# A change to a kernel

A Trainium2 kernel in raw Bass. Each change is traced through the code before it is run; then its result is given, and at the end why.

## The inputs

From the reference program:

~~~python
D_MODEL = 1024
BATCH = 1
SEQ = 1024
DEPTH = 2
ATTN_WIDTH = D_MODEL // 2
CONV_CHANNELS = D_MODEL - ATTN_WIDTH
V_HEAD_DIM = 64
N_HEADS = ATTN_WIDTH // V_HEAD_DIM
QK_NOPE_DIM = 64
QK_ROPE_DIM = 32
QK_HEAD_DIM = QK_NOPE_DIM + QK_ROPE_DIM
Q_LORA_RANK = 384
KV_LORA_RANK = 256
CONV_GROUPS = 8
CONV_KERNEL = 3
D_FF = 4 * D_MODEL
PLE_DIM = 256
ROPE_THETA = 10000.0
Q_BLOCK = 128
EPS = 1e-6
IN_SPLITS = (Q_LORA_RANK, KV_LORA_RANK, QK_ROPE_DIM, CONV_CHANNELS, CONV_CHANNELS, CONV_CHANNELS)
IN_WIDTH = sum(IN_SPLITS)
kernel_name = "hybrid_mla_shortconv_sandwich_encoder"
_drawn_inputs = setup_inputs
def setup_inputs(seed: int = 0) -> dict:
    key = jax.random.key(seed)
    ks = jax.random.split(key, 24)
    f32 = jnp.float32
    def w(k, shape, fan_in):
        return jax.random.normal(k, shape, f32) * (fan_in ** -0.5)
    def gain(k, dim):
        return 1.0 + 0.02 * jax.random.normal(k, (DEPTH, dim), f32)
    return {
        "x": jax.random.normal(ks[0], (BATCH, SEQ, D_MODEL), f32),
        "p": jax.random.normal(ks[1], (DEPTH, BATCH, SEQ, PLE_DIM), f32),
        "g_pre_mix": gain(ks[2], D_MODEL),
        "w_in": w(ks[3], (DEPTH, D_MODEL, IN_WIDTH), D_MODEL),
        "g_q_a": gain(ks[4], Q_LORA_RANK),
        "w_q_b": w(ks[5], (DEPTH, Q_LORA_RANK, N_HEADS * QK_HEAD_DIM), Q_LORA_RANK),
        "g_kv_a": gain(ks[6], KV_LORA_RANK),
        "w_kv_b": w(ks[7], (DEPTH, KV_LORA_RANK, N_HEADS * (QK_NOPE_DIM + V_HEAD_DIM)), KV_LORA_RANK),
        "w_conv": w(ks[8], (DEPTH, CONV_KERNEL, CONV_CHANNELS), CONV_KERNEL),
        "g_attn_out": gain(ks[9], ATTN_WIDTH),
        "g_conv_out": gain(ks[10], CONV_CHANNELS),
        "w_out": w(ks[11], (DEPTH, ATTN_WIDTH + CONV_CHANNELS, D_MODEL), ATTN_WIDTH + CONV_CHANNELS),
        "g_post_mix": gain(ks[12], D_MODEL),
        "g_pre_mlp": gain(ks[13], D_MODEL),
        "w_mlp_up": w(ks[14], (DEPTH, D_MODEL, D_FF), D_MODEL),
        "w_mlp_down": w(ks[15], (DEPTH, D_FF, D_MODEL), D_FF),
        "g_post_mlp": gain(ks[16], D_MODEL),
        "g_pre_ple": gain(ks[17], D_MODEL),
        "w_ple_gate": w(ks[18], (DEPTH, D_MODEL, D_MODEL), D_MODEL),
        "w_ple_proj": w(ks[19], (DEPTH, PLE_DIM, D_MODEL), PLE_DIM),
        "g_post_ple": gain(ks[20], D_MODEL),
    }
def setup_inputs(seed=0):
    import zlib
    import numpy as np
    out = dict(_drawn_inputs(seed))
    spreads = {}
    factors = {'g_q_a': 5.512,
     'g_kv_a': 3.125,
     'g_attn_out': 4.783,
     'g_conv_out': 5.129,
     'g_post_mix': 3.526,
     'g_pre_mlp': 3.687,
     'g_post_mlp': 4.165,
     'g_pre_ple': 8.0,
     'g_post_ple': 4.534}
    for name, (base, spread) in spreads.items():
        noise = np.random.default_rng([zlib.crc32(name.encode()), seed]).standard_normal(out[name].shape)
        drawn = base * np.exp(spread * noise) if base else spread * noise
        out[name] = __import__('jax').numpy.asarray(drawn.astype(out[name].dtype))
    for name, factor in factors.items():
        out[name] = (out[name] * factor).astype(out[name].dtype)
    return out
~~~

## The kernel

This version passes the check below. Parts that the changes do not touch are left out, as marked.

~~~python
import math
from contextlib import ExitStack
import concourse.bass as bass
import numpy as np
from concourse import mybir
DEPTH, SEQ, D = 2, 1024, 1024
P = 128
HALF = 512
DC = D // P
HEADS, NOPE, ROPE, V_DIM = 8, 64, 32, 64
QK = NOPE + ROPE
Q_RANK, KV_RANK = 384, 256
# ... lines 13 to 17 left out
UNIT = 1024
SLOTS = 4
RAW = 2
PAIRS = HEADS // 2
IN_UNITS = QC + KVC + 1 + 3 * (CONV // P)
# ... lines 23 to 25 left out
E_UNITS = 2
GATE_UNITS = DC
O_AT = IN_UNITS
M_AT = O_AT + OUT_UNITS
E_AT = M_AT + MLP_UNITS
G_AT = E_AT + E_UNITS
UNITS = G_AT + GATE_UNITS
# ... lines 33 to 35 left out
STEPS = SEQ // P
MIX_STORED = 16 * 2 * (CONV // P + 2 * HEADS)
IN_KIND = ([("q", c) for c in range(QC)] + [("kv", c) for c in range(KVC)]
           + [(k, j) for j in range(3) for k in ("C", "u", "B")] + [("kr", 0), ("C", 3), ("u", 3), ("B", 3)])
# ... lines 40 to 46 stand in the diff
    return sum(IN_KIND[u][0] in kinds for u, _ in IN_OUTS[:n])
CHUNKS = CONV // P
MULT_AT = [15, 22, 29, 35]
# ... lines 50 to 56 left out
LORA = [range(QC), range(QC, QC + KVC)]
AHEAD = [("pre", -1, t, c) for t in range(2) for c in range(DC)]
OUT_TAIL = [("out", n) for n in range(13)] + [("factor", 0)] + [("pre", 0, 0, c) for c in range(3)]
# ... lines 60 to 71 stand in the diff
    return (AHEAD if e in AHEAD else SQUARES).index(e)
def sum_number(e):
    where = AHEAD if e in AHEAD else SQUARES
    return sum(not is_first(o) for o in where[:where.index(e)])
SUMS = sum(not is_first(e) for e in SQUARES)
# ... lines 77 to 79 left out
G_POST = [13, 29, 45]
# ... lines 81 to 83 left out
G_ALL = 81
def encoder(nc, x_in, w_units, w_head, p_in, gains, table, consts, out):
# ... lines 86 to 89 left out
    def sb(name, shape, dt, where=ctx):
        return where.enter_context(nc.sbuf_tensor(name, shape, dt))
    def sem(name):
        return ctx.enter_context(nc.semaphore(name))
    def dram(name, shape, dt):
        return nc.dram_tensor(name, shape, dt, kind="Internal").ap()
    def hs(t):
        return slice(t * HALF, (t + 1) * HALF)
    with ctx:
# ... lines 99 to 102 left out
        hh = sb("hh", [P, DC, SEQ], f32r)
        hl = sb("hl", [P, DC, SEQ], f32r)
        rpre = sb("rpre", [P, 2, HALF], f32)
        sq = sb("sq", [P, 2, HALF], f32)
        accy = sb("accy", [P, 2, HALF], f32)
        xacc = sb("xacc", [P, HALF], f32)
        tmp = sb("tmp", [P, HALF], f32)
        gv = sb("gv", [P, G_ALL], f32)
        cst = sb("cst", [P, 5, P], f32)
        eps = sb("eps", [P, 1], f32)
        carry = sb("carry", [P, 1], f32)
        mx = sb("mx", [P, 2], f32)
        nm = sb("nm", [P, 2], f32)
# ... lines 116 to 124 stand in the diff
                uu = sb("uu", [P, SEQ + 2], f32, inp)
                bb = sb("bb", [P, 2, SEQ], f32, inp)
                cv = sb("cv", [P, SEQ], f32, inp)
                cvs = sb("cvs", [P, 2, HALF], f32, inp)
                cvr = sb("cvr", [P, 2, HALF], f32, inp)
# ... lines 130 to 133 left out
            vl = sb("vl", [P, 8, 3 * V_DIM], f32r, att)
            pr = sb("pr", [P, 2, SEQ], f32, att)
            pth = sb("pth", [P, 2, 8, 256], f32r, att)
            ptl = sb("ptl", [P, 2, 8, 256], f32r, att)
# ... lines 138 to 147 stand in the diff
        const_in = sem("const_in")
        eps_set = sem("eps_set")
        gains_in = sem("gains_in")
        tab_in = sem("tab_in")
        w_in = [sem(f"w_in{i}") for i in range(RAW)]
        w_hi = sem("w_hi")
        w_lo = sem("w_lo")
# ... lines 155 to 162 stand in the diff
        pre_lo = sem("pre_lo")
        pre_stat = sem("pre_stat")
        pre_ln = sem("pre_ln")
# ... lines 166 to 168 left out
        post_r = sem("post_r")
        post_mul = sem("post_mul")
        x_new = sem("x_new")
# ... lines 172 to 182 left out
        pads = sem("pads")
# ... lines 184 to 231 left out
        mix_copy = sem("mix_copy")
# ... lines 233 to 239 left out
        f_zero = sem("f_zero")
        e_out = sem("e_out")
        e_copy = sem("e_copy")
        gate_out = sem("gate_out")
        gate_z = sem("gate_z")
        gate_s = sem("gate_s")
        gate_y = sem("gate_y")
        NORMS = 3
        def pre_at(L, k):
            return L * NORMS + (k + 1)
        def post_at(L, k):
            return L * NORMS + k
        def last_read(L, w, g=0):
# ... lines 253 to 263 left out
        def slot_free(L, w, g=0):
# ... lines 265 to 272 left out
            return last_read(L, w - SLOTS)
        gatt = gv[:, G_ATT:G_ATT + PAIRS]
        def head_unit(a, h_or_l):
            ring, held = ((wh, hh), (wl, hl))[h_or_l]
# ... lines 277 to 282 stand in the diff
            return square_number(e) + 1 + (0 if L is None else L * len(SQUARES) + len(AHEAD))
        def sum_at(L, e):
            return sum_number(e) + 1 + (0 if L is None else L * SUMS + SUMS_AHEAD)
        def sum_of(e):
            kind, k, t, c = e
# ... lines 288 to 296 left out
        def _(sp):
            def load(L, w, g=0):
                sp.wait_ge(w_lo, L * UNITS + g * 4 + w + 1)
                sp.dma_start(raw[:, w % RAW, :],
                             w_units[bass.ds(L, 1), bass.ds(g * 4 + w, 1), :, :].rearrange("a b p n -> p (a b n)")
                             ).then_inc(w_in[w % RAW], 16)
# ... lines 303 to 322 stand in the diff
                load_head(0)
                def store_conv(j):
                    sp.wait_ge(cv_lo, L * 8 + 2 * j + 2)
# ... lines 326 to 332 stand in the diff
                load_head(1)
                store_conv(2)
                store_conv(3)
                def store_attention(j, a, t):
                    sp.wait_ge(o_lo, L * 2 * HEADS + j * 4 + a * 2 + t + 2)
# ... lines 338 to 354 left out
                def load_mix(c, done):
                    sp.dma_start(hh[:, c, :].bitcast(f32), mix_hi[c]).then_inc(done, 16)
                    sp.dma_start(hl[:, c, :].bitcast(f32), mix_lo[c]).then_inc(done, 16)
                sp.wait_ge(q_out, (L + 1) * 2 * HEADS)
                sp.wait_ge(mix_stored, L * MIX_STORED + MIX_STORED - 96)
# ... lines 360 to 364 left out
                sp.wait_ge(s_out, (L + 1) * HEADS * STEPS)
                for c in (5, 6):
                    load_mix(c, mix_in)
                load(L, O_AT + SLOTS)
                store_attention(PAIRS - 1, 1, 0)
                store_attention(PAIRS - 1, 1, 1)
# ... lines 371 to 377 stand in the diff
                    for i in range(4):
                        load(L, M_AT + i, g)
                load_stage(L, HEADS, p_in[bass.ds(L, 1), 0, :, :].rearrange("a p n -> p (a n)"))
# ... lines 381 to 392 stand in the diff
            def split_product(dst, ah, al, bh, bl, start, stop):
                nc.tensor.matmul(dst, ah, bh, start=start, stop=False)
# ... lines 395 to 409 left out
            def unit_ready(L, w, g=0):
                pe.wait_ge(w_lo, L * UNITS + g * 4 + w + 1 + RAW)
            def pre_stats(L, k, t):
                if k == -1:
                    pe.wait_ge(summed, L * SUMS + SUMS_AHEAD - (1 - t) * (DC - 1))
                else:
                    pe.wait_ge(summed, sum_at(L, last_of("pre", k, t)))
                if t == 1:
                    pe.wait_ge(pre_ln, pre_at(L, k) * 2 + 1)
                nc.tensor.matmul(ps[:, 7, :], ones, (xacc, tmp)[t][:, :], start=True, stop=True).then_inc(pre_stat, 1)
            def post_stats(L, k, t):
                pe.wait_ge(summed, sum_at(L, last_of("post", k, t)))
                if t == 1:
                    pe.wait_ge(post_ln, post_at(L, k) * 2 + 1)
# ... lines 424 to 430 stand in the diff
                    pe.wait_ge(cv_sq, L * 8 + 2 * j + t + 1)
                    if j:
                        pe.wait_ge(cv_ln, L * 8 + 2 * j + t - 1)
                    nc.tensor.matmul(ps[:, 4 + t, :], blocks, cvs[:, t, :], start=True, stop=True).then_inc(cv_stat, 1)
                def lora_stat(i):
# ... lines 436 to 438 left out
                    nc.tensor.matmul(ps[:, 6, :], ones, accy[:, i % 2, :], start=True, stop=True).then_inc(lr_stat, 1)
                for n in range(len(IN_OUTS) + 1):
                    if n < len(IN_OUTS):
# ... lines 442 to 444 left out
                        if n >= 4:
                            kind = IN_KIND[IN_OUTS[n - 4][0]][0]
                            if kind in BY_ACT:
                                pe.wait_ge(in_act, L * 16 + outputs_of(BY_ACT, n - 3))
# ... lines 449 to 453 left out
                        unit_output(n % 4, u % SLOTS, t, ready).then_inc(in_out, 1)
# ... lines 455 to 616 left out
                def down(g, t, banks=4, first=False, between={}):
                    pe.wait_ge(up_lo, L * 4 * GROUPS + g * 4 + 2 * t + 2)
                    for m in range(DC):
# ... lines 620 to 626 left out
                        two_tiles(4 + m % banks, (M_AT + 2 + m // 4) % SLOTS, m, t).then_inc(down_out, 1)
                        if m in between:
                            between[m]()
                R = pre_at(L, 0)
# ... lines 631 to 633 left out
                pe.wait_ge(pre_ln, R * 2 + 2)
# ... lines 635 to 641 left out
                def embed(t, ms):
                    for m in ms:
# ... lines 644 to 646 left out
                        if n in (8, 9):
                            pe.wait_ge(gate_z, L * 16 + n - 7)
                        elif n >= 4:
                            pe.wait_ge(e_copy, L * 16 + n - 3)
                        two_tiles(m % 4, (E_AT + m // 4) % SLOTS, m, t).then_inc(e_out, 1)
                def gate(n):
# ... lines 653 to 656 left out
                    if n < 2:
                        pe.wait_ge(e_copy, L * 16 + 5 + n)
                    elif n < 4:
                        pe.wait_ge(e_copy, L * 16 + 13 + n - 2)
                    elif n < 6:
                        pe.wait_ge(gate_z, L * 16 + n - 1)
                    elif n < 8:
                        pe.wait_ge(e_copy, L * 16 + 9 + n)
                    else:
                        pe.wait_ge(gate_z, L * 16 + n - 3)
                    ready = pre_ready(pre_at(L, 1), t) if n in (0, 2) else None
                    unit_output(bank, (G_AT + m) % SLOTS, t, ready).then_inc(gate_out, 1)
# ... lines 669 to 674 left out
                gate(1)
                embed(1, range(8))
                gate(2)
# ... lines 678 to 684 stand in the diff
        def _(act):
            def table_of_exp_and_ln():
                nc.scalar.add_instruction(mybir.InstLoadActFuncSet(
                    name=nc.get_next_instruction_name(), act_func_set_id=6, ins=[], outs=[],
                    engine=mybir.EngineType.Activation))
            def copy(dst, src, **more):
                return nc.scalar.activation(dst, src, ACT.Copy, **more)
            def split_unit(L, w, g=0):
                act.wait_ge(w_in[w % RAW], (L * (UNITS // RAW) + g * (4 // RAW) + w // RAW) * 16 + 16)
                if w >= SLOTS:
                    act.wait_ge(*slot_free(L, w, g))
                copy(wh[:, w % SLOTS, :, :].rearrange("p k m -> p (k m)"), raw[:, w % RAW, :]).then_inc(w_hi, 1)
            def split_stage(L, k, dst):
                act.wait_ge(stage_in, (L * STAGES + k) * 16 + 16)
                copy(dst, stage[:, 0:dst.shape[1]]).then_inc(stage_hi, 1)
            def square(L, e, src):
                k = sum_number(e)
                if is_first(e):
                    dst = sum_of(e)
                else:
                    if L is not None or k >= 2:
                        act.wait_ge(summed, sum_at(L, e) - 2)
                    dst = sq[:, k % 2, :]
                nc.scalar.activation(dst, src, ACT.Square).then_inc(squared, 1)
            def split_head(L, h, a):
                split_stage(L, h, head_unit(a, 0).rearrange("p k m -> p (k m)"))
            def factor(dst, bank, width, stat, ln, r, count, bias=eps, part=slice(None)):
                act.wait_ge(stat, count)
                more = {} if bias is None else {"bias": bias[:, :]}
                nc.scalar.activation(dst, ps[part, bank, :], ACT.Ln, scale=1.0 / width, **more).then_inc(ln, 1)
                act.wait_ge(ln, count)
                nc.scalar.activation(dst, dst, ACT.Exp, scale=-0.5).then_inc(r, 1)
            def pre_factor(L, k, t):
                factor(rpre[:, t, :], 7, D, pre_stat, pre_ln, pre_r, pre_at(L, k) * 2 + t + 1)
            def post_factor(L, k, t):
# ... lines 720 to 744 stand in the diff
                            act.wait_ge(u_raw, L * 8 + 2 * (j - 1) + t + 1)
                        copy(cc[:, hs(t)], ps[:, n % 4, :]).then_inc(in_act, 1)
                    if kind == "B":
# ... lines 748 to 750 left out
                        copy(bb[:, j % 2, hs(t)], ps[:, n % 4, :]).then_inc(in_act, 1)
                    if n == 4:
                        factor(rpre[:, 1, :], 7, D, pre_stat, pre_ln, pre_r, pre_at(L, -1) * 2 + 2)
                    if kind == "kr":
                        act.wait_ge(kr_f, L * 2 + t + 1)
                        for a in range(2):
                            copy(kh[NOPE:P, a, hs(t)], kr[NOPE:P, :]).then_inc(kr_hi, 1)
# ... lines 758 to 769 left out
                    for j in range(CHUNKS):
# ... lines 771 to 777 left out
                        if CY_AT[j] + 1 == n and j < CHUNKS - 1:
                            if j:
                                act.wait_ge(mix_stored, L * MIX_STORED + 32 * j)
                            for t2 in range(2):
                                act.wait_ge(cv_y, L * 8 + 2 * j + t2 + 1)
                                copy(cyh[:, hs(t2)], cv[:, hs(t2)]).then_inc(cv_hi, 1)
                    if t == 1 and u + SLOTS < IN_UNITS:
                        split_unit(L, u + SLOTS)
                    if n == 31:
                        act.wait_ge(*last_read(L, IN_UNITS - SLOTS))
                        split_head(L, 0, 0)
                def latents(cs):
                    for c in cs:
                        copy(hh[:, c, :], zr[:, c, :]).then_inc(lr_hi, 1)
                def keys_and_values(h, a, t, bank):
                    H = L * HEADS + h
                    act.wait_ge(kv_out, H * 2 + t + 1)
                    copy(accy[:, t, :], ps[:, bank, :]).then_inc(v_f, 1)
                    copy(kh[0:NOPE, a, hs(t)], ps[0:NOPE, bank, :]).then_inc(k_hi, 1)
                def queries(h, a, t, bank):
                    act.wait_ge(q_f, (L * HEADS + h) * 2 + t + 1)
                    copy(hh[:, HA + a, hs(t)], (tmp, xacc)[t][:, :]).then_inc(q_hi, 1)
                def values_by_token(h, a, t, bank):
                    act.wait_ge(v_out, L * HEADS + h + 1)
                    copy(vh[:, :, 2 * a * V_DIM:(2 * a + 1) * V_DIM],
                         ps[:, bank, :].rearrange("p (c d) -> p c d", c=STEPS)).then_inc(v_hi, 1)
# ... lines 804 to 879 left out
                for t in range(2):
                    act.wait_ge(cv_y, L * 8 + 6 + t + 1)
                    copy(cyh[:, hs(t)], cv[:, hs(t)]).then_inc(cv_hi, 1)
# ... lines 883 to 897 left out
                for e in OUT_TAIL:
                    if e[0] == "out":
                        m, t = OUT_OUTS[e[1]]
# ... lines 901 to 909 stand in the diff
                        post_factor(L, 0, e[1])
                    else:
                        pre_chunk(L, *e[1:])
                        if e == ("pre", 0, 1, 3):
                            pre_factor(L, 0, 0)
                def hidden(g, t):
                    for i in range(2):
                        k = L * 4 * GROUPS + g * 4 + 2 * t + i
                        act.wait_ge(up_v, k + 1)
                        nc.scalar.activation(gh[:, i, hs(t)], accy[:, 1, :], ACT.Square).then_inc(up_hi, 1)
                        nc.scalar.activation(accy[:, 0, :], accy[:, 1, :], ACT.Square).then_inc(up_sq, 1)
# ... lines 921 to 930 left out
                    hidden(g, 1)
                    split_two(g + 1, 0)
# ... lines 933 to 939 stand in the diff
                post_factor(L, 1, 0)
# ... lines 941 to 956 stand in the diff
                post_factor(L, 1, 1)
                for c in range(DC):
                    pre_chunk(L, 1, 1, c)
                pre_factor(L, 1, 0)
                gates(0)
                gates(1)
                for c in range(DC):
                    embedding(1, c)
                split_unit(L, G_AT + 2)
# ... lines 966 to 978 stand in the diff
            def low(dst, whole, high):
                return V.tensor_tensor(dst, whole, high.bitcast(f32), ALU.subtract)
            def split_unit(L, w, g=0):
                dve.wait_ge(w_hi, L * UNITS + g * 4 + w + 1)
                low(wl[:, w % SLOTS, :, :].rearrange("p k m -> p (k m)"), raw[:, w % RAW, :],
                    wh[:, w % SLOTS, :, :].rearrange("p k m -> p (k m)")).then_inc(w_lo, 1)
# ... lines 985 to 988 left out
                split_stage(L, h, head_unit(a, 1).rearrange("p k m -> p (k m)"), head_unit(a, 0).rearrange("p k m -> p (k m)"))
            def pre_low(L, k, t, c):
# ... lines 991 to 1030 stand in the diff
                        dve.wait_ge(cv_lo, L * 8 + 2 * j)
                    w = [gv[:, G_TAP + 3 * j + k:G_TAP + 3 * j + k + 1] for k in range(3)]
                    V.tensor_scalar(cv[:, :], uu[:, 1:SEQ + 1], w[1], None, ALU.mult).then_inc(tap, 1)
                    for i, k in ((1, 0), (2, 2)):
                        dve.wait_ge(tap, L * 12 + 3 * j + i)
                        V.scalar_tensor_tensor(cv[:, :], uu[:, k:SEQ + k], w[k], cv[:, :], ALU.mult, ALU.add).then_inc(tap, 1)
                def conv_gate(j):
                    dve.wait_ge(tap, L * 12 + 3 * j + 3)
                    dve.wait_ge(in_act, L * 16 + outputs_of(BY_ACT, IN_OUTS.index((IN_KIND.index(("B", j)), 1)) + 1))
                    V.tensor_tensor(cv[:, :], cv[:, :], bb[:, j % 2, :], ALU.mult).then_inc(cv_raw, 1)
                def conv_norm(j):
                    for t in range(2):
                        dve.wait_ge(cv_r, L * 8 + 2 * j + t + 1)
                        V.scalar_tensor_tensor(cv[:, hs(t)], cv[:, hs(t)], gv[:, G_CONV + j:G_CONV + j + 1],
                                               cvr[:, t, :], ALU.mult, ALU.mult).then_inc(cv_y, 1)
# ... lines 1046 to 1048 left out
                        low(cyl[:, hs(t)], cv[:, hs(t)], cyh[:, hs(t)]).then_inc(cv_lo, 1)
                for n in range(len(IN_OUTS)):
                    u, t = IN_OUTS[n]
# ... lines 1052 to 1058 stand in the diff
                        V.tensor_tensor(zr[:, j + (QC if kind == "kv" else 0), hs(t)], src, rpre[:, t, :], ALU.mult).then_inc(in_dve, 1)
                    if kind == "u":
                        dve.wait_ge(in_act, L * 16 + outputs_of(BY_ACT, n))
                        V.tensor_tensor(uu[:, 1 + t * HALF:1 + (t + 1) * HALF], src, cc[:, hs(t)], ALU.mult).then_inc(u_raw, 1)
                    if kind == "kr":
# ... lines 1064 to 1068 left out
                        V.tensor_tensor(kr[one, :], ps[one, n % 4, :], tab[one, hs(t)], ALU.mult).then_inc(kr_cos, 1)
                        dve.wait_ge(kr_cos, L * 2 + t + 1)
                        V.tensor_tensor(kr[QK:P, :], kr[one, :], sq[one, 0, :], ALU.add).then_inc(kr_sum, 1)
                        dve.wait_ge(kr_sum, L * 2 + t + 1)
                        V.tensor_tensor(kr[one, :], kr[one, :], sq[one, 0, :], ALU.add).then_inc(in_dve, 1)
                        dve.wait_ge(in_dve, L * 12 + outputs_of(BY_DVE, n + 1))
                        V.tensor_tensor(kr[both, :], kr[both, :], rpre[both, t, :], ALU.mult).then_inc(kr_f, 1)
                        for a in range(2):
                            dve.wait_ge(kr_hi, L * 4 + 2 * t + a + 1)
                            low(kl[both, a, hs(t)], kr[both, :], kh[both, a, hs(t)]).then_inc(kr_lo, 1)
                    for i in range(4):
                        if LY_AT[i] == n:
                            dve.wait_ge(lr_r, L * 4 + i + 1)
                            for c in LORA[i % 2]:
                                z = zr[:, c, hs(i // 2)]
                                V.scalar_tensor_tensor(z, z, gv[:, G_Q + c:G_Q + c + 1], accy[:, i % 2, :],
                                                       ALU.mult, ALU.mult).then_inc(lr_y, 1)
# ... lines 1086 to 1098 left out
                def latents(cs):
                    for c in cs:
                        dve.wait_ge(lr_hi, L * 5 + (3, 4, 0, 1, 2).index(c) + 1)
                        low(hl[:, c, :], zr[:, c, :], hh[:, c, :]).then_inc(lr_lo, 1)
                def keys_and_values(h, a, t, bank):
                    dve.wait_ge(k_hi, (L * HEADS + h) * 2 + t + 1)
                    low(kl[0:NOPE, a, hs(t)], ps[0:NOPE, bank, :], kh[0:NOPE, a, hs(t)]).then_inc(k_lo, 1)
                def queries(h, a, t, bank):
                    dve.wait_ge(q_out, (L * HEADS + h) * 2 + t + 1)
                    V.tensor_tensor((tmp, xacc)[t][:, :], ps[:, bank, :], tab[:, hs(t)], ALU.mult).then_inc(q_f, 1)
                def low_of_queries(h, a, t):
                    dve.wait_ge(q_hi, (L * HEADS + h) * 2 + t + 1)
                    low(hl[:, HA + a, hs(t)], (tmp, xacc)[t][:, :], hh[:, HA + a, hs(t)]).then_inc(q_lo, 1)
                def values_by_token(h, a, t, bank):
                    at = (slice(None), slice(None), slice(2 * a * V_DIM, (2 * a + 1) * V_DIM))
                    dve.wait_ge(v_hi, L * HEADS + h + 1)
                    low(vl[at], ps[:, bank, :].rearrange("p (c d) -> p c d", c=STEPS), vh[at]).then_inc(v_lo, 1)
# ... lines 1116 to 1193 left out
                output(HEADS - 1, 1, 0, PAIRS - 1)
                low_of_output(HEADS - 1, 1, 0)
                output(HEADS - 1, 1, 1, PAIRS - 1)
# ... lines 1197 to 1203 stand in the diff
                        k = L * 4 * GROUPS + g * 4 + 2 * t + i
                        dve.wait_ge(up_out, k + 1)
                        V.scalar_tensor_tensor(accy[:, 1, :], ps[:, 2 * t + i, :], 0.0, rpre[:, t, :], ALU.max, ALU.mult).then_inc(up_v, 1)
                        dve.wait_ge(up_sq, k + 1)
                        low(gl[:, i, hs(t)], accy[:, 0, :], gh[:, i, hs(t)]).then_inc(up_lo, 1)
# ... lines 1209 to 1215 stand in the diff
                        split_unit(L, M_AT + at + i, g)
                dve.wait_ge(pre_r, pre_at(L, 0) * 2 + 1)
                hidden(0, 0)
                dve.wait_ge(pre_r, pre_at(L, 0) * 2 + 2)
                hidden(0, 1)
                split_two(1, 0)
                dve.wait_ge(f_zero, L * 2 + 2)
# ... lines 1223 to 1236 left out
                def gates(n):
                    m, t = GATE_OUTS[n]
                    if n in (0, 2):
                        dve.wait_ge(pre_r, pre_at(L, 1) * 2 + t + 1)
# ... lines 1241 to 1261 stand in the diff
                acc = sum_of(e)
                pool.wait_ge(squared, square_at(L, e))
                if L is not None or sum_number(e):
                    pool.wait_ge(summed, sum_at(L, e) - 1)
                nc.gpsimd.tensor_tensor(acc, acc, sq[:, sum_number(e) % 2, :], ALU.add).then_inc(summed, 1)
            pool.wait_ge(eps_set, 1)
            for e in AHEAD:
# ... lines 1269 to 1277 stand in the diff
                    u, t = IN_OUTS[n]
                    kind, j = IN_KIND[u]
                    if kind == "u":
# ... lines 1281 to 1283 left out
                        nc.gpsimd.tensor_tensor(piece, piece, rpre[:, t, :], ALU.mult).then_inc(u_once, 1)
                        pool.wait_ge(u_once, k)
                        nc.gpsimd.tensor_tensor(piece, piece, rpre[:, t, :], ALU.mult).then_inc(u_done, 1)
                    for j in range(CHUNKS):
                        if MULT_AT[j] == n:
                            pool.wait_ge(cv_raw, L * 4 + j + 1)
                            for t2 in range(2):
                                nc.gpsimd.tensor_tensor(cv[:, hs(t2)], cv[:, hs(t2)], rpre[:, t2, :], ALU.mult).then_inc(cv_done, 1)
# ... lines 1292 to 1299 left out
                for e in SQUARES:
# ... lines 1301 to 1303 left out
                        add_square(L, e)
                    if e[:2] == ("pre", 0) and e[3] == DC - 1:
# ... lines 1306 to 1312 stand in the diff
    a = {k: np.ascontiguousarray(v) for k, v in inputs.items()}
    def tiles(w, rows, cols):
        return np.stack([w[:, r:r + P][:, :, cols] for r in rows], axis=2)
# ... lines 1316 to 1320 left out
    units = []
    for kind, c in IN_KIND:
# ... lines 1323 to 1327 left out
        units.append(tiles(a["w_in"], k_all, cols))
    for m in range(DC):
        units.append(tiles(a["w_out"], k_all, m * P + np.arange(P)))
    for g in range(GROUPS):
        for i in range(2):
            units.append(tiles(a["w_mlp_up"], k_all, (2 * g + i) * P + np.arange(P)))
        for h in range(2):
            units.append(np.concatenate([tiles(a["w_mlp_down"], (2 * g * P, (2 * g + 1) * P), m * P + np.arange(P))
                                         for m in range(4 * h, 4 * h + 4)], axis=2))
    for h in range(2):
        units.append(np.concatenate([tiles(a["w_ple_proj"], (0, P), m * P + np.arange(P))
# ... lines 1339 to 1345 stand in the diff
        rope = h * QK + NOPE + np.arange(ROPE)
        q = tiles(a["w_q_b"], range(0, Q_RANK, P), np.concatenate([nope, rope, rope[swap]]))
        kv = tiles(a["w_kv_b"], range(0, KV_RANK, P), h * (NOPE + V_DIM) + np.arange(NOPE + V_DIM))
        heads.append(np.concatenate([q, kv], axis=2))
# ... lines 1350 to 1354 left out
    gains = np.ascontiguousarray(np.concatenate(
# ... lines 1356 to 1383 left out
~~~

## The check

Each version is built for the chip and then run in the instruction-level simulator with its race detector on. The run must end, and the outputs must be finite and agree with the reference within bounds. A version can fail by a data race, a semaphore race, a deadlock, NaN or inf, wrong values, a read of memory that it has not written, or a refusal by the build. The simulator fills memory that was never written with NaN and refuses most reads of bytes that still belong to an earlier tile.

## Change 1, to the kernel above

~~~diff
--- before.py
+++ after.py
@@ -40,7 +40,7 @@
 IN_BLOCKS = [list(range(a, min(a + SLOTS, IN_UNITS))) for a in range(0, IN_UNITS, SLOTS)]
 IN_OUTS = [(u, t) for b in IN_BLOCKS for t in range(2) for u in b]
 OUT_OUTS = [(m, t) for b in (range(4), range(4, 8)) for t in range(2) for m in b]
-GATE_OUTS = [(m, t) for b in ((0, 1), (2, 3, 4, 5), (6, 7)) for t in range(2) for m in b]
+GATE_OUTS = [(m, t) for b in ((0, 1), (2, 3), (4, 5, 6, 7)) for t in range(2) for m in b]
 BY_ACT = ("C", "B")
 BY_DVE = ("q", "kv", "kr")
 def outputs_of(kinds, n):
@@ -60,12 +60,15 @@
 OUT_TAIL += [("out", 13)] + [("pre", 0, 0, c) for c in range(3, 6)] + [("out", 14)]
 OUT_TAIL += [("pre", 0, 0, c) for c in range(6, 8)] + [("out", 15), ("factor", 1)]
 OUT_TAIL += [("pre", 0, 1, c) for c in range(8)]
+GATE_TAIL = [("gate", n) for n in range(13)] + [("factor", 0)]
+for n, c in ((13, 0), (14, 2), (15, 4)):
+    GATE_TAIL += [("pre", 2, 0, c), ("pre", 2, 0, c + 1), ("gate", n)]
+GATE_TAIL += [("pre", 2, 0, 6), ("pre", 2, 0, 7), ("factor", 1)] + [("pre", 2, 1, c) for c in range(DC)]
 SQUARES = [("lora", i, 0, c) for i in range(4) for c in LORA[i % 2]]
 SQUARES += [e if e[0] == "pre" else ("post", 0) + OUT_OUTS[e[1]][::-1] for e in OUT_TAIL if e[0] != "factor"]
 SQUARES += [("post", 1, t, c) for t in range(2) for c in range(DC)]
 SQUARES += [("pre", 1, t, c) for t in range(2) for c in range(DC)]
-SQUARES += [("post", 2, t, m) for m, t in GATE_OUTS]
-SQUARES += [("pre", 2, t, c) for t in range(2) for c in range(DC)]
+SQUARES += [e if e[0] == "pre" else ("post", 2) + GATE_OUTS[e[1]][::-1] for e in GATE_TAIL if e[0] != "factor"]
 def is_first(e):
     return e[3] == (QC if e[0] == "lora" and e[1] % 2 else 0)
 def square_number(e):
@@ -116,9 +119,6 @@
         ident, ones, blocks = cst[:, 0, :], cst[:, 1, :], cst[:, 2, :]
         HA, HB = 5, 7
         with ExitStack() as att:
-            kh = sb("kh", [P, 2, SEQ], f32r, att)
-            kl = sb("kl", [P, 2, SEQ], f32r, att)
-            tab = sb("tab", [P, SEQ], f32, att)
             with ExitStack() as inp:
                 zr = sb("zr", [P, QC + KVC, SEQ], f32, inp)
                 cc = sb("cc", [P, SEQ], f32, inp)
@@ -138,10 +138,14 @@
             of = sb("of", [P, HALF], f32, att)
             yh = sb("yh", [P, HALF], f32r, att)
             yl = sb("yl", [P, HALF], f32r, att)
-        x = sb("x", [P, DC, SEQ], f32)
-        facc = sb("facc", [P, DC, SEQ], f32)
+            sb("gap", [P, 16], f32, att)
+            kh = sb("kh", [P, 2, SEQ], f32r, att)
+            kl = sb("kl", [P, 2, SEQ], f32r, att)
+            tab = sb("tab", [P, SEQ], f32, att)
         gh = sb("gh", [P, 2, SEQ], f32r)
         gl = sb("gl", [P, 2, SEQ], f32r)
+        xf = sb("xf", [P, 2, 2, DC, HALF], f32)
+        x, facc = xf[:, :, 0, :, :], xf[:, :, 1, :, :]
         ps = ctx.enter_context(nc.psum_tensor("ps", [P, 8, HALF], f32))
         mix_hi = dram("mix_hi", [8, P, SEQ], f32)
         mix_lo = dram("mix_lo", [8, P, SEQ], f32)
@@ -155,8 +159,9 @@
         stage_in = sem("stage_in")
         stage_hi = sem("stage_hi")
         stage_lo = sem("stage_lo")
-        x_back = sem("x_back")
-        x_stored = sem("x_stored")
+        x_first = [sem(f"x_first{i}") for i in range(4)]
+        x_back = [sem(f"x_back{t}") for t in range(2)]
+        x_stored = [sem(f"x_stored{t}") for t in range(2)]
         squared = sem("squared")
         summed = sem("summed")
         pre_hi = sem("pre_hi")
@@ -277,6 +282,8 @@
             return held[:, HB, 0:HEAD_UNIT].rearrange("p (k m) -> p k m", k=5) if a else ring[:, HEAD_SLOT, 0:5, :]
         def rows(a):
             return slice(a * V_DIM, (a + 1) * V_DIM)
+        def gate_of(n):
+            return (tmp if n >= 12 else xacc)[:, :]
         def step(L, h, s):
             return (L * HEADS + h) * STEPS + s
         def square_at(L, e):
@@ -303,20 +310,26 @@
             def load_stage(L, k, src):
                 sp.wait_ge(stage_lo, L * STAGES + k + 1)
                 sp.dma_start(stage[:, 0:src.shape[1]], src).then_inc(stage_in, 16)
+            def load_x(i):
+                t, half = i // 2, slice(i % 2 * 4, i % 2 * 4 + 4)
+                sp.dma_start(x[:, t, half, :], x_in[:, half, hs(t)]).then_inc(x_first[i], 16)
+            sp.dma_start(gv[:, :], gains[0]).then_inc(const_in, 16)
+            load_x(0)
+            load_x(1)
             sp.dma_start(cst[:, :, :], consts).then_inc(const_in, 16)
-            sp.dma_start(gv[:, :], gains[0]).then_inc(const_in, 16)
+            load(0, 0)
+            load(0, 1)
+            load_x(2)
+            load_x(3)
+            load(0, 2)
+            load(0, 3)
             for t in range(2):
-                sp.dma_start(x[:, :, hs(t)], x_in[:, :, hs(t)]).then_inc(const_in, 16)
-            sp.wait_ge(const_in, 64)
-            for t in range(2):
-                sp.dma_start(out[:, :, hs(t)], x[:, :, hs(t)]).then_inc(x_stored, 16)
+                sp.dma_start(out[:, :, hs(t)], x_in[:, :, hs(t)]).then_inc(x_stored[t], 16)
             with sp.Fori(0, DEPTH) as L:
-                load(L, 0)
-                load(L, 1)
                 sp.wait_ge(pre_lo, pre_at(L, -1) * 16 + 16)
                 sp.dma_start(gv[:, :], gains[bass.ds(L, 1), :, :].rearrange("a p n -> p (a n)")).then_inc(gains_in, 16)
                 sp.wait_ge(squared, square_at(L, SQUARES[0]) - 1)
-                sp.wait_ge(x_stored, L * 32 + 32)
+                sp.wait_ge(x_stored[1], L * 16 + 16)
                 sp.dma_start(tab[:, :], table).then_inc(tab_in, 16)
                 def load_head(h):
                     load_stage(L, h, w_head[bass.ds(L, 1), bass.ds(h, 1), :, :].rearrange("a b p n -> p (a b n)"))
@@ -326,7 +339,7 @@
                     sp.dma_start(mix_hi[4 + j], cyh[:, :].bitcast(f32)).then_inc(mix_stored, 16)
                     sp.dma_start(mix_lo[4 + j], cyl[:, :].bitcast(f32)).then_inc(mix_stored, 16)
                 stores_before = {15: 0, 18: 1}
-                for w in range(2, O_AT + RAW):
+                for w in range(SLOTS, O_AT + RAW):
                     if w in stores_before:
                         store_conv(stores_before[w])
                     load(L, w)
@@ -371,7 +384,8 @@
                 sp.wait_ge(mix_stored, (L + 1) * MIX_STORED)
                 load_mix(3, mix_last)
                 sp.wait_ge(mix_copy, L * 16 + 1)
-                sp.dma_start(x[:, :, :], out[:, :, :]).then_inc(x_back, 16)
+                for t in range(2):
+                    sp.dma_start(x[:, t, :, :], out[:, :, hs(t)]).then_inc(x_back[t], 16)
                 for w in range(O_AT + 5, M_AT):
                     load(L, w)
                 with sp.Fori(0, GROUPS) as g:
@@ -381,12 +395,16 @@
                 for w in range(E_AT, G_AT + 2):
                     load(L, w)
                 load_stage(L, HEADS + 1, p_in[bass.ds(L, 1), 1, :, :].rearrange("a p n -> p (a n)"))
-                for w in range(G_AT + 2, UNITS):
+                for w in range(G_AT + 2, UNITS + SLOTS):
                     load(L, w)
-                for t in range(2):
-                    sp.wait_ge(x_new, post_at(L, 2) * 16 + t * 8 + 8)
-                    sp.dma_start(out[:, :, hs(t)], x[:, :, hs(t)]).then_inc(x_stored, 16)
-            sp.wait_ge(x_stored, 32 * (DEPTH + 1))
+                sp.wait_ge(x_new, post_at(L, 2) * 16 + 8)
+                sp.dma_start(out[:, :, hs(0)], x[:, 0, :, :]).then_inc(x_stored[0], 16)
+                sp.wait_ge(x_new, post_at(L, 2) * 16 + 16)
+                sp.dma_start(out[:, :, hs(1)], x[:, 1, :, :]).then_inc(x_stored[1], 16)
+            for t in range(2):
+                sp.wait_ge(x_stored[t], 16 * (DEPTH + 1))
+            for w in range(RAW):
+                sp.wait_ge(w_in[w], (DEPTH * UNITS + SLOTS) // RAW * 16)
             sp.wait_ge(mix_stored, MIX_STORED * DEPTH)
         @block.tensor
         def _(pe):
@@ -424,7 +442,7 @@
                 nc.tensor.matmul(ps[:, 6, :], ones, accy[:, t, :], start=True, stop=True).then_inc(post_stat, 1)
             def pre_ready(R, t):
                 return lambda k: pe.wait_ge(pre_lo, R * 16 + t * 8 + k + 1)
-            pe.wait_ge(const_in, 64)
+            pe.wait_ge(const_in, 32)
             with pe.Fori(0, DEPTH) as L:
                 R = pre_at(L, -1)
                 def conv_stat(j, t):
@@ -678,7 +696,7 @@
                 pre_stats(L, 1, 1)
                 for n in range(3, 16):
                     gate(n)
-                    if n == 14:
+                    if n == 12:
                         post_stats(L, 2, 0)
                 post_stats(L, 2, 1)
         @block.scalar
@@ -720,25 +738,30 @@
                 factor(accy[:, t, :], 6, D, post_stat, post_ln, post_r, post_at(L, k) * 2 + t + 1)
             def pre_chunk(L, k, t, c):
                 g_at = G_FIRST if L is None else G_PRE[k]
-                if L is not None:
+                if L is None:
+                    act.wait_ge(x_first[2 * t + c // 4], 16)
+                else:
                     act.wait_ge(x_new, post_at(L, k) * 16 + t * 8 + c + 1)
-                copy(hh[:, c, hs(t)], x[:, c, hs(t)], scale=gv[:, g_at + c:g_at + c + 1]).then_inc(pre_hi, 1)
-                square(L, ("pre", k, t, c), x[:, c, hs(t)])
+                copy(hh[:, c, hs(t)], x[:, t, c, :], scale=gv[:, g_at + c:g_at + c + 1]).then_inc(pre_hi, 1)
+                square(L, ("pre", k, t, c), x[:, t, c, :])
             table_of_exp_and_ln()
-            act.wait_ge(const_in, 64)
+            act.wait_ge(const_in, 32)
             act.wait_ge(eps_set, 1)
             for t in range(2):
                 for c in range(DC):
                     pre_chunk(None, -1, t, c)
+                for w in (2 * t, 2 * t + 1):
+                    split_unit(0, w)
             with act.Fori(0, DEPTH) as L:
-                for w in range(SLOTS):
-                    split_unit(L, w)
                 factor(rpre[:, 0, :], 7, D, pre_stat, pre_ln, pre_r, pre_at(L, -1) * 2 + 1)
-                act.wait_ge(x_stored, L * 32 + 32)
-                act.wait_ge(pre_lo, pre_at(L, -1) * 16 + 16)
                 for n in range(len(IN_OUTS)):
                     u, t = IN_OUTS[n] if n < len(IN_OUTS) else (None, None)
                     kind, j = IN_KIND[u] if u is not None else (None, None)
+                    if n == 9:
+                        act.wait_ge(x_stored[0], L * 16 + 16)
+                    if n == 18:
+                        act.wait_ge(x_stored[1], L * 16 + 16)
+                        act.wait_ge(pre_lo, pre_at(L, -1) * 16 + 16)
                     if kind == "C":
                         act.wait_ge(in_out, L * 36 + n + 1)
                         if j:
@@ -901,9 +924,9 @@
                         act.wait_ge(mix_out, L * 16 + e[1] + 1)
                         if e[1] == 0:
                             act.wait_ge(mix_stored, (L + 1) * MIX_STORED)
-                        copy(facc[:, m, hs(t)], ps[:, e[1] % 4, :]).then_inc(mix_copy, 1)
+                        copy(facc[:, t, m, :], ps[:, e[1] % 4, :]).then_inc(mix_copy, 1)
                         act.wait_ge(mix_copy, L * 16 + e[1] + 1)
-                        square(L, ("post", 0, t, m), facc[:, m, hs(t)])
+                        square(L, ("post", 0, t, m), facc[:, t, m, :])
                         if t == 1:
                             split_unit(L, O_AT + m + SLOTS)
                     elif e[0] == "factor":
@@ -933,7 +956,7 @@
                 for t in range(2):
                     for c in range(DC):
                         act.wait_ge(down_add, (L + 1) * 16 * GROUPS - 16 + 8 * t + c + 1)
-                        square(L, ("post", 1, t, c), facc[:, c, hs(t)])
+                        square(L, ("post", 1, t, c), facc[:, t, c, :])
                 split_stage(L, HEADS, gh[:, 0, :])
                 split_unit(L, G_AT)
                 split_unit(L, G_AT + 1)
@@ -941,16 +964,16 @@
                 split_stage(L, HEADS + 1, gh[:, 1, :])
                 def embedding(t, c):
                     act.wait_ge(e_out, L * 16 + t * 8 + c + 1)
-                    copy(facc[:, c, hs(t)], ps[:, c % 4, :]).then_inc(e_copy, 1)
+                    copy(facc[:, t, c, :], ps[:, c % 4, :]).then_inc(e_copy, 1)
                 def gates(n):
                     m, t = GATE_OUTS[n]
                     act.wait_ge(gate_z, L * 16 + n + 1)
-                    nc.scalar.activation(xacc[:, :], xacc[:, :], ACT.Sigmoid).then_inc(gate_s, 1)
+                    z = gate_of(n)
+                    nc.scalar.activation(z, z, ACT.Sigmoid).then_inc(gate_s, 1)
                     act.wait_ge(gate_y, L * 16 + n + 1)
-                    square(L, ("post", 2, t, m), facc[:, m, hs(t)])
-                    w = G_AT + m + SLOTS
-                    if t == 1 and w < UNITS:
-                        split_unit(L, w)
+                    square(L, ("post", 2, t, m), facc[:, t, m, :])
+                    if t == 1:
+                        split_unit(L, G_AT + m + SLOTS)
                 for c in range(DC):
                     pre_chunk(L, 1, 0, c)
                     embedding(0, c)
@@ -966,13 +989,14 @@
                 split_unit(L, G_AT + 3)
                 table_of_exp_and_ln()
                 pre_factor(L, 1, 1)
-                for n in range(2, 16):
-                    gates(n)
-                table_of_exp_and_ln()
-                for t in range(2):
-                    post_factor(L, 2, t)
-                    for c in range(DC):
-                        pre_chunk(L, 2, t, c)
+                for e in GATE_TAIL[2:]:
+                    if e[0] == "gate":
+                        gates(e[1])
+                    elif e[0] == "factor":
+                        table_of_exp_and_ln()
+                        post_factor(L, 2, e[1])
+                    else:
+                        pre_chunk(L, *e[1:])
         @block.vector
         def _(dve):
             V = nc.vector
@@ -991,40 +1015,39 @@
                 g_at = G_FIRST if L is None else G_PRE[k]
                 R = 0 if L is None else pre_at(L, k)
                 dve.wait_ge(pre_hi, R * 16 + t * 8 + c + 1)
-                V.scalar_tensor_tensor(hl[:, c, hs(t)], x[:, c, hs(t)], gv[:, g_at + c:g_at + c + 1],
+                V.scalar_tensor_tensor(hl[:, c, hs(t)], x[:, t, c, :], gv[:, g_at + c:g_at + c + 1],
                                        hh[:, c, hs(t)].bitcast(f32), ALU.mult, ALU.subtract).then_inc(pre_lo, 1)
+            def residual_chunk(L, k, t, c):
+                i = post_at(L, k) * 16 + t * 8 + c + 1
+                f, xc = facc[:, t, c, :], x[:, t, c, :]
+                V.scalar_tensor_tensor(f, f, gv[:, G_POST[k] + c:G_POST[k] + c + 1], accy[:, t, :],
+                                       ALU.mult, ALU.mult).then_inc(post_mul, 1)
+                dve.wait_ge(post_mul, i)
+                V.tensor_tensor(xc, xc, f, ALU.add).then_inc(x_new, 1)
+                if c:
+                    pre_low(L, k, t, c - 1)
+                if c == DC - 1:
+                    pre_low(L, k, t, c)
             def residual(L, k, splits={}):
-                R = post_at(L, k)
                 for t in range(2):
-                    dve.wait_ge(post_r, R * 2 + t + 1)
+                    if k == 0:
+                        dve.wait_ge(x_back[t], L * 16 + 16)
+                    dve.wait_ge(post_r, post_at(L, k) * 2 + t + 1)
                     for c in range(DC):
-                        i = R * 16 + t * 8 + c + 1
-                        f, xc = facc[:, c, hs(t)], x[:, c, hs(t)]
-                        V.scalar_tensor_tensor(f, f, gv[:, G_POST[k] + c:G_POST[k] + c + 1], accy[:, t, :],
-                                               ALU.mult, ALU.mult).then_inc(post_mul, 1)
-                        dve.wait_ge(post_mul, i)
-                        V.tensor_tensor(xc, xc, f, ALU.add).then_inc(x_new, 1)
-                        if c:
-                            pre_low(L, k, t, c - 1)
+                        residual_chunk(L, k, t, c)
                         if (t, c) in splits:
                             split_unit(L, splits[t, c])
-                    pre_low(L, k, t, DC - 1)
             V.memset(eps[:, :], EPS).then_inc(eps_set, 1)
             V.memset(mx[:, :], 0.0).then_inc(w_lo, RAW)
             V.memset(nm[:, 0:1], 0.0).then_inc(stage_lo, 1)
             V.memset(nm[:, 1:2], 0.0).then_inc(o_lo, 1)
-            dve.wait_ge(const_in, 64)
+            dve.wait_ge(const_in, 32)
             for t in range(2):
                 for c in range(DC):
                     pre_low(None, -1, t, c)
+                for w in (2 * t, 2 * t + 1):
+                    split_unit(0, w)
             with dve.Fori(0, DEPTH) as L:
-                for w in range(SLOTS):
-                    split_unit(L, w)
-                dve.wait_ge(x_stored, L * 32 + 32)
-                dve.wait_ge(squared, square_at(L, SQUARES[0]) - 1)
-                dve.wait_ge(tab_in, L * 16 + 16)
-                dve.wait_ge(gains_in, L * 16 + 16)
-                dve.wait_ge(pads, L * 2 + 2)
                 def conv_taps(j):
                     dve.wait_ge(u_done, L * 8 + 2 * j + 2)
                     if j:
@@ -1052,7 +1075,18 @@
                     kind, j = IN_KIND[u]
                     if n in (0, 4):
                         dve.wait_ge(pre_r, pre_at(L, -1) * 2 + t + 1)
-                    if kind is not None and kind not in BY_ACT:
+                    if n == 8:
+                        dve.wait_ge(x_stored[0], L * 16 + 16)
+                    if n == 10:
+                        dve.wait_ge(pads, L * 2 + 2)
+                    if n == 15:
+                        dve.wait_ge(gains_in, L * 16 + 16)
+                    if n == 19:
+                        dve.wait_ge(x_stored[1], L * 16 + 16)
+                        dve.wait_ge(squared, square_at(L, SQUARES[0]) - 1)
+                    if n == 26:
+                        dve.wait_ge(tab_in, L * 16 + 16)
+                    if kind not in BY_ACT:
                         dve.wait_ge(in_out, L * 36 + n + 1)
                     src = ps[:, n % 4, :]
                     if kind in ("q", "kv"):
@@ -1197,7 +1231,6 @@
                 low_of_output(HEADS - 1, 1, 1)
                 for w in range(O_AT + SLOTS, O_AT + 2 * SLOTS + 1):
                     split_unit(L, w)
-                dve.wait_ge(x_back, L * 16 + 16)
                 residual(L, 0, {(0, 3): M_AT + 1, (0, 6): M_AT + 2, (1, 0): M_AT + 3})
                 def hidden(g, t):
                     for i in range(2):
@@ -1209,7 +1242,7 @@
                 def add(g, t, banks=4):
                     for m in range(DC):
                         dve.wait_ge(down_out, L * 16 * GROUPS + g * 16 + t * 8 + m + 1)
-                        f = facc[:, m, hs(t)]
+                        f = facc[:, t, m, :]
                         V.tensor_tensor(f, f, ps[:, 4 + m % banks, :], ALU.add).then_inc(down_add, 1)
                 def split_two(g, at):
                     for i in range(2):
@@ -1241,21 +1274,24 @@
                     dve.wait_ge(gate_out, L * 16 + n + 1)
                     if n:
                         dve.wait_ge(gate_y, L * 16 + n)
-                    V.tensor_tensor(xacc[:, :], ps[:, n % 4 if n >= 4 else n % 2, :], rpre[:, t, :], ALU.mult).then_inc(gate_z, 1)
+                    V.tensor_tensor(gate_of(n), ps[:, n % 4 if n >= 4 else n % 2, :], rpre[:, t, :], ALU.mult).then_inc(gate_z, 1)
                     dve.wait_ge(gate_s, L * 16 + n + 1)
-                    f = facc[:, m, hs(t)]
+                    f = facc[:, t, m, :]
                     dve.wait_ge(e_copy, L * 16 + t * 8 + m + 1)
-                    V.tensor_tensor(f, f, xacc[:, :], ALU.mult).then_inc(gate_y, 1)
-                    w = G_AT + m + SLOTS
-                    if t == 1 and w < UNITS:
-                        split_unit(L, w)
+                    V.tensor_tensor(f, f, gate_of(n), ALU.mult).then_inc(gate_y, 1)
+                    if t == 1:
+                        split_unit(L, G_AT + m + SLOTS)
                 gates(0)
                 gates(1)
                 split_unit(L, G_AT + 2)
                 split_unit(L, G_AT + 3)
-                for n in range(2, 16):
-                    gates(n)
-                residual(L, 2)
+                for e in GATE_TAIL[2:]:
+                    if e[0] == "gate":
+                        gates(e[1])
+                    elif e[0] == "factor":
+                        dve.wait_ge(post_r, post_at(L, 2) * 2 + e[1] + 1)
+                    else:
+                        residual_chunk(L, *e[1:])
         @block.gpsimd
         def _(pool):
             def add_square(L, e):
@@ -1269,9 +1305,8 @@
                 if not is_first(e):
                     add_square(None, e)
             with pool.Fori(0, DEPTH) as L:
-                pool.wait_ge(x_stored, L * 32 + 32)
-                pool.wait_ge(pre_lo, pre_at(L, -1) * 16 + 16)
-                pool.wait_ge(squared, square_at(L, SQUARES[0]) - 1)
+                pool.wait_ge(x_stored[0], L * 16 + 16)
+                pool.wait_ge(pre_lo, pre_at(L, -1) * 16 + 8)
                 nc.gpsimd.tensor_tensor(uu[:, 0:1], eps[:, :], eps[:, :], ALU.subtract).then_inc(pads, 1)
                 nc.gpsimd.tensor_tensor(uu[:, SEQ + 1:SEQ + 2], eps[:, :], eps[:, :], ALU.subtract).then_inc(pads, 1)
                 for n in range(len(IN_OUTS)):
@@ -1306,7 +1341,7 @@
                         t = e[2]
                         pool.wait_ge(x_new, post_at(L, 0) * 16 + t * 8 + 8)
                         nc.gpsimd.tensor_tensor(carry[:, :], eps[:, :], eps[:, :], ALU.add)
-                        nc.gpsimd.memset(facc[:, :, hs(t)], 0.0).then_inc(f_zero, 1)
+                        nc.gpsimd.memset(facc[:, t, :, :], 0.0).then_inc(f_zero, 1)
 def kernel(**inputs):
     import concourse.bacc as _bacc
     from concourse.bass_utils import run_bass_kernel_spmd as _run
@@ -1339,7 +1374,8 @@
                                      for m in range(4 * h, 4 * h + 4)], axis=2))
     for m in range(DC):
         units.append(tiles(a["w_ple_gate"], k_all, m * P + np.arange(P)))
-    w_units = np.ascontiguousarray(np.stack(units, axis=1).reshape(DEPTH, UNITS, P, UNIT))
+    w_units = np.stack(units, axis=1).reshape(DEPTH, UNITS, P, UNIT)
+    w_units = np.ascontiguousarray(np.concatenate([w_units, np.roll(w_units, -1, axis=0)[:, :SLOTS]], axis=1))
     heads = []
     for h in range(HEADS):
         nope = h * QK + np.arange(NOPE)
~~~

### Trace

1. Hunks in order.
- `GATE_OUTS`: the gate blocks become (0,1), (2,3), (4..7).
- `GATE_TAIL` and `SQUARES`: k=2 residual and pre chunks interleave with gates 13 to 15.
- Buffers: kh, kl, tab move to the end of `att` after a 64-byte `gap`. gh, gl come first outside it. x and facc become slices of `xf`, indexed by half t.
- Semaphores: `x_first` (4), `x_back` (2), `x_stored` (2).
- `gate_of`: xacc for n<12, tmp after.
- SP: new prologue order, units 0..3 loaded ahead, loads run to UNITS+SLOTS, split stores.
- PE: const_in 32, `post_stats(L, 2, 0)` moved to n==12.
- ACT, DVE: start-of-layer waits moved to chosen n, weight splits of the next layer's first four units pulled forward.
- Pool: shorter waits.
- Host: `w_units` gains four rolled units.

2. Space and overlap. Outside `att`: gh 8 KiB, gl 8 KiB, xf 64 KiB, so 80 KiB from the base, as before. Offsets without padding: gh/gl 0..16K, x0 16..32K, facc0 32..48K, x1 48..64K, facc1 64..80K. In `inp`: zr 0..20K, cc ..24K, uu 4104 bytes from 24K, bb from 28680, cv from 36872, cvs from 40968, cvr 45064..49160. Lines 130 to 133 are unseen. uu's 8 extra bytes explain `gap`: it pushes kh past the end of `inp`. No visible growth over the limit.

3. Are x's old bytes overwritten before the store ends? IN_OUTS: n=0..3 q0,q1,q2,kv0 at t0; 4..7 at t1; 8 is kv1, 9 C0, 10 u0, 11 B0; 12..15 their t1; 26 kr. zr chunks 0..3 lie over gh/gl, whose matmuls precede in_out on PE. Chunk 4 is x0, first written at n=8, after `if n == 8: dve.wait_ge(x_stored[0], ...)`. cc at n=9 and bb at n=11 lie in x0, and ACT waits x_stored[0] at n=9. kh at n=26 lies in x1/facc1, and ACT has waited x_stored[1] at n=18.

4. The tail of cvr reaches into x1. ACT writes it in the conv factor, whose position is in lines 758 to 769 or 771 to 777. MULT_AT[0]=15 puts the pool multiply at n=15 and the factor after it; that it falls at n>=18 is not shown. The deciding line is left out. The same holds for LY_AT against `if n == 15: dve.wait_ge(gains_in, ...)`.

5. Other readers of x0: do ACT squares and DVE pre_low finish first? DVE waits pre_r at n=0, which follows pre_stats t0, which waits `summed` over every t0 square. PE's in_out also follows pre_lo. So zr, cc and uu writes come after every t0 read.

6. Pool pads lost the `squared` wait. uu[0] lies in x0 chunk 4 and uu[SEQ+1] in chunk 6. Pool's own last add_square (pre,2,1,7), or the last of AHEAD, waited on `squared` for a later count, and pre_lo +8 covers the DVE reads. x_stored[0] covers the DMA. The dropped wait was redundant.

7. tab lies in facc1. SP waits pre_lo +16, squared and x_stored[1] before loading; DVE's last facc1 read precedes the last pre_lo. DVE reads tab at n=26 after tab_in.

8. Reload of x. `sp.wait_ge(mix_copy, L * 16 + 1)` precedes both halves; the first mix copy waited the whole mix_stored, and mix_out follows all attention matmuls on PE, which complete in order. The old bytes there (pr, pth, ptl, of, yh, yl, kh) are consumed. DVE waits `x_back[t]` in residual with k==0. Each half has its own semaphore, so the Trainium skill's DMA page warning about two in-flight transfers sharing one does not bite. out was written under x_stored, which ACT waited before mix_copy.

9. Weight prefetch. UNITS = 18+8+64+2+8 = 100 if the unseen counts follow the group structure, divisible by RAW and SLOTS. w=100 in layer L: w_lo target L*100+101 equals unit 0 of L+1. w_in count (L*50+50+1)*16 is likewise layer L+1's first. Row 100..103 of `w_units` is the rolled next layer. Splits by m with t==1: n=2,3,6,7,12,13,14,15 give G_AT+4..G_AT+11, in order. `slot_free` returns last_read(L, w-SLOTS) = gate unit m. gate(8) needs unit G_AT+4, split in gates(2). SP's load 103 needs unit 101, split in gates(13), before x_new +8: no cycle. Final counts: 204/2*16 per parity, matching the end wait.

10. Prologue: load(0,2) waits w_lo 3, given by DVE after pre_low t0, needing x_first[0], [1] and unit 0, all issued earlier. load_x(2), (3) precede it. It advances.

11. Gate banks: gate 4 waits gate_z 3 (gate 2, bank 0); gate 6 e_copy 15; gate 8 gate_z 5. The bank rule does not depend on m.

12. Does pre(2,0,c) overwrite hh/hl that gates still read? The t0 gates end at n=11; ACT reaches pre(2,0,0) after gates(12), which waited gate_z 13, hence gate_out 13. Gates 13..15 read t1 only. DVE pre_low stands after its own gate_out 13.

13. Accumulators: pre(2,0) sums go to xacc, and gates 12..15 use tmp; gate 11's last xacc read is at gate_y 12, waited by ACT. pre(2,1,0) writes tmp after gate_y 16. tmp's earlier reader, pre_stats(1,1), precedes gate 3 on PE. Clear.

14. `post_stats(L, 2, 0)` after gate 12 waits the square of gate 11, the last t0 post in SQUARES; it needs nothing from gate 13 on. Factor 0 writes accy[:,0]; post t1 sums use accy[:,1]. post_stats t1 waits post_ln, freeing bank 6. DVE chunk 1 raises x_new before pre_low(0) waits pre_hi: no cycle, and ACT's square order equals SQUARES.

15. Of the pre_lo chunks, the next layer's first matmul needs only chunk 0, which now comes before gates 13..15 are read from PSUM. Banks clobbered? PE first passes `post_stats(L, 2, 1)`, which waits the square of gate 15, hence gate_z 16. It holds.

16. ACT tables: Sigmoid after the Exp/Ln load occurred already for gates(2) after pre_factor; the Trainium skill's ScalarE page says a load is normally put before an activation needing another set. Factor 1 leaves the exp set last.

17. Weighing. No fault stands in the printed lines. What stays unclosed is placement against unseen LY_AT and the conv factor; a miss there would be a data race. The riskiest new access is PE's early start of the next layer over gate banks, closed by `post_stats(L, 2, 1)`. A pass is expected.

Verdict before the run: it passes the check (chance of passing: 80 in 100).

### Result

The version passed the check.

## Why change 1 passed

A near version deadlocked:

~~~text
DeadlockException: Deadlock detected!
simulate(): machine quiescent with 14 timeline(s) still parked — deadlock:
  Core 0: SP waits for DVE, DVE waits for ACT, ACT waits for SP.
  The program has branches, so an instruction said to be still to come may never run.
  Core 0: SP is stuck at I-688 (DMACopy, kernel.py:401): x_new (Sem130) is 38 and must be >= 40. DVE I-10168 (TensorTensor, kernel.py:1027) adds 1 on each pass of its loop, and DVE is stuck in that loop at I-10895; 47 more instructions would add to it.
[cut]
~~~

From that version to this one:

~~~diff
--- before.py
+++ after.py
@@ -396,9 +396,8 @@
                     load(L, w)
                 load_stage(L, HEADS + 1, p_in[bass.ds(L, 1), 1, :, :].rearrange("a p n -> p (a n)"))
-                for w in range(G_AT + 2, UNITS + 3):
+                for w in range(G_AT + 2, UNITS + SLOTS):
                     load(L, w)
                 sp.wait_ge(x_new, post_at(L, 2) * 16 + 8)
                 sp.dma_start(out[:, :, hs(0)], x[:, 0, :, :]).then_inc(x_stored[0], 16)
-                load(L, UNITS + 3)
                 sp.wait_ge(x_new, post_at(L, 2) * 16 + 16)
                 sp.dma_start(out[:, :, hs(1)], x[:, 1, :, :]).then_inc(x_stored[1], 16)
~~~

The tightest point is the load of the last prefetched unit, UNITS+3 = 103, against SP's wait for the first half's residual.

In `GATE_TAIL`, ("gate", 15) stands after ("pre", 2, 0, 5) and before chunks 6 and 7. Gate 15 is m=7, t=1, so ACT and DVE both run `split_unit(L, G_AT + m + SLOTS)` for 92+7+4 = 103 before those chunks. `for w in range(G_AT + 2, UNITS + SLOTS):` issues that load before `sp.wait_ge(x_new, post_at(L, 2) * 16 + 8)`. Its own wait, w_lo 104 in layer 0, needs only unit 101, split in gates(13). SP therefore waits on chunks 6 and 7, which stand behind gate 15, only after it has issued the load that gate 15's split consumes.

The near version stopped at `UNITS + 3` and put `load(L, UNITS + 3)` after that wait. Its message says x_new is 38 and must be 40: 2·16+8 = 40, and 38 is six chunks, exactly where gate 15 falls. DVE needs ACT's high split, ACT needs the load, and SP needs chunks 6 and 7. That matches SP waits for DVE, DVE for ACT, ACT for SP. The uncut text names only SP's semaphore, so w_hi and w_in are likely.

The rule, that a load must precede any wait on its own issuing queue that depends on its consumer, comes from the code; the message confirms the cycle.

The trace in hindsight. The forecast was right. Step 9 decided it: "load 103 needs unit 101, split in gates(13), before x_new +8: no cycle" is correct. Its list of splits already gives unit 103 (G_AT+11) to gates(15), but it omits the other half, that gates(15) stands ahead of chunks 6 and 7.

Step 6 is false in "waited on `squared` for a later count". The removed wait is L·len(SQUARES)+16, and the last add's count is the same; the redundancy stands.

Steps 2 (why `gap` exists), 4 (cvr and `gains_in`), 9 (`slot_free`) and 13 (`sum_of`) rest on left-out lines. The pass with the race detector settles step 4's doubts for the simulator; it settles nothing about a chip.

To carry over. When prefetch loads and partial stores share one in-order issuing queue, find for each load the steps that consume it, and check that no earlier wait on that queue needs work queued behind any of them.
